# A change to a kernel

A Trainium2 kernel in raw Bass. Each change is traced through the code before it is run; then its result is given, and at the end why.

## The inputs

From the reference program:

~~~python
D_MODEL = 1024
BATCH = 1
SEQ = 512
DEPTH = 2
GRID_W = 64
CTX_LEN = 256
N_HEADS = 8
QK_NOPE = 64
QK_ROPE = 32
V_HEAD = 64
Q_LORA = 384
KV_LORA = 256
W_ATTN_IN = Q_LORA + KV_LORA + QK_ROPE
ATTN_SCALE = 1.0 / math.sqrt(QK_NOPE + QK_ROPE)
Q_BLOCK = 128
ROPE_THETA = 10000.0
FOURIER_GROUPS = 6
FOURIER_GROUP_W = 64
W_FOURIER = FOURIER_GROUPS * FOURIER_GROUP_W
SSM_GROUP_W = 16
SSM_GROUPS = 24
SSM_STATE = 64
W_SSM = SSM_GROUPS * SSM_GROUP_W
W_IN = W_ATTN_IN + W_FOURIER + W_SSM
N_BRANCH = 3
D_FF = 4 * D_MODEL
EPS = 1e-6
kernel_name = "hybrid_mla_fnet_s5_prefix_block"
~~~

The reference program's inputs, by name, type and shape:

~~~text
x: float32 [1, 512, 1024]
c: float32 [1, 1024]
ctx: float32 [1, 256, 1024]
c_ctx: float32 [1024]
ada_w: float32 [2, 1024, 6144]
ada_b: float32 [2, 6144]
ln1: float32 [2, 1024]
ln2: float32 [2, 1024]
w_in: float32 [2, 1024, 1440]
q_norm: float32 [2, 384]
w_uq: float32 [2, 384, 768]
kv_norm: float32 [2, 256]
w_ukv: float32 [2, 256, 1024]
ssm_a_re: float32 [2, 2, 24, 64]
ssm_a_im: float32 [2, 2, 24, 64]
ssm_log_step: float32 [2, 2, 24]
ssm_b_re: float32 [2, 2, 24, 64, 16]
ssm_b_im: float32 [2, 2, 24, 64, 16]
ssm_c_re: float32 [2, 2, 24, 16, 64]
ssm_c_im: float32 [2, 2, 24, 16, 64]
ssm_d: float32 [2, 384]
w_glu: float32 [2, 384, 384]
b_glu: float32 [2, 384]
w_br_attn: float32 [2, 512, 1024]
w_br_fourier: float32 [2, 384, 1024]
w_br_ssm: float32 [2, 384, 1024]
w_gate: float32 [2, 1024, 3072]
b_gate: float32 [2, 3072]
w_out: float32 [2, 1024, 1024]
w_mlp1: float32 [2, 1024, 4096]
w_mlp2: float32 [2, 4096, 1024]
final_norm: float32 [1024]
~~~

## The kernel

This version passes the check below. Parts that the changes do not touch are left out, as marked.

~~~python
from contextlib import ExitStack
import numpy as np
import concourse.bass as bass
from concourse import mybir
F32 = mybir.dt.float32
F32R = mybir.dt.float32r
ALU = mybir.AluOpType
ACT = mybir.ActivationFunctionType
AXX = mybir.AxisListType.X
P = 128
D = 1024
KD = D // P
LAT, CTX = 512, 256
TOK = LAT + CTX
DEPTH = 2
# ... lines 16 to 35 left out
EPS = 1e-6
N_IN, N_GATES, N_BRANCH, N_OUT, QUARTERS = 12, 24, 10, 8, 4
N_PAIRS = 4
GATES, BRANCHES = N_IN, N_IN + N_GATES + N_PAIRS
OUTS = BRANCHES + N_BRANCH
MLP = OUTS + N_OUT
N_TILES = MLP + QUARTERS * 16
ENDS = (2, 5, 9)
TURN = (0, 3, 1, 2)
VALUES_PAIR = (2, 3)
def slots(l):
    before, between = 16, 5 - (l == 0)
    gates = [("gate", k) for k in range(3 - 2 * l, N_GATES)]
    return (gates[:before - 1] + [("y", i) for i in range(3)] + gates[before - 1:before - 1 + between]
# ... lines 50 to 55 stand in the diff
ADA_AFTER = {3: 2, 4: 3}
DOT_SLOTS, DOT_AHEAD = 2, 6
ROW5 = ADA_TILES - KD
ROW5_FIRST = ADA_TILES
IN_TABLES, OUT_TABLES = (24, 25, 27, 28, 30, 31), (40, 41, 43, 44, 46, 47)
DOT_KINDS = ((0, 0, ROW5, KD, 2), (1, 0, ROW5, KD, 7), (1, 1, 0, 2 * KD, 11), (0, 1, 0, ADA_TILES, 20))
VECTORS_AT = (2, 7, 19)
def dot_plan():
    items, c, t, free = [], None, 0, 0
    for col, layer, first, n, start in DOT_KINDS:
        if col != c:
            items.append(("vector", col, VECTORS_AT[sum(i[0] == "vector" for i in items)]))
            c = col
        t, free = max(t, start), 0 if start > t else free
# ... lines 70 to 99 left out
        self.sem, self.book, self.new = sem, book, {}
        self.n, self.body, self.first = 0, None, 0
    def mark(self, key, by=1):
        self.n += by
        self.new[key] = (self.n, self.body)
        return by
    def at(self, key, turn=0):
        n, body = self.book.get(key, (1, None))
        if body is not None:
            n = turn * self.book["loop", body] + n
        return n
# ... lines 111 to 117 left out
def build(nc, A, out, book):
    ctx = ExitStack()
    with ctx:
        BASE = 1152
        EXTRA, CONST = BASE, BASE + 15744
        RING = CONST + 8640
        HREG = RING + (RAW_SLOTS + 2 * W_SLOTS) * KD * P * 4
        REST = HREG + 2 * KD * TOK * 4
        def at(name, off, shape, dt=F32):
            return nc.alloc_sbuf_tensor_at(name, shape, dt, offset=off)
# ... lines 128 to 148 left out
        gain = const("gain", [P, DEPTH, 2, KD, 2])
# ... lines 150 to 162 left out
        raw = at("raw", RING, [P, RAW_SLOTS, KD * P])
        whi = at("whi", RING + RAW_SLOTS * 4096, [P, W_SLOTS, KD * P], F32R)
        wlo = at("wlo", RING + (RAW_SLOTS + W_SLOTS) * 4096, [P, W_SLOTS, KD * P], F32R)
# ... lines 166 to 238 left out
        s5 = [Tables(), Tables()]
        L0, L1 = s5
# ... lines 241 to 244 left out
        L0.b_in = rest("b_in0", 16896, [P, 2, GROUPS, GP])
# ... lines 246 to 255 left out
        L1.b_in = rest("b_in1", W + 5120, [P, 2, GROUPS, GP])
# ... lines 257 to 274 left out
        ps = ctx.enter_context(nc.psum_tensor("ps", [P, 4, 1024], F32))
# ... lines 276 to 293 left out
        ada_turned = signal("ada_turned")
        ada_ready = signal("ada_ready")
# ... lines 296 to 305 left out
        prep_loaded = signal("prep_loaded")
        prep_c_loaded = signal("prep_c_loaded")
        prep_act = signal("prep_act")
        prep_dve = signal("prep_dve")
# ... lines 310 to 326 left out
        lo_ready = signal("lo_ready")
# ... lines 328 to 416 left out
        def product(pe, p, w, kts, xh, xl, n, first, last):
            ins = None
            for i, (kw, kx) in enumerate(kts):
                for j, (ww, xx) in enumerate(((whi, xh), (whi, xl), (wlo, xh))):
# ... lines 421 to 425 left out
        def high_step(pe, p, w, k, n):
            for ww in (whi, wlo):
                for h, a, b in halves_of(n):
                    pe.matmul(bank(p, h, a, b), ww[:, w % W_SLOTS, k * P:(k + 1) * P], hh[:, k, a:b],
                              start=(k == 0 and ww is whi), stop=False)
        def low_step(pe, p, w, k, n):
            for h, a, b in halves_of(n):
                ins = pe.matmul(bank(p, h, a, b), whi[:, w % W_SLOTS, k * P:(k + 1) * P], hl[:, k, a:b],
# ... lines 434 to 489 left out
        def pe_end(pe, key, n, w, xh, xl):
            for h in range(2):
                a, b = h * (n // 2), (h + 1) * (n // 2)
                for k in range(FULL, KD):
# ... lines 494 to 502 left out
                    for i in range(KD):
                        for j, (ww, xx) in enumerate(((whi, xh), (whi, xl), (wlo, xh))):
# ... lines 505 to 514 left out
        def pe_start(pe, key, n, w):
            pe.wait_ge(x_add.sem, x_add.at(added(key, KD - 2, 1)))
            for h in range(2):
                a, b = h * (n // 2), (h + 1) * (n // 2)
                for k in range(KD):
                    pe.wait_ge(hi_ready.sem, hi_ready.at((*key, k, h)))
                    for i in range(3):
                        if h == 0 and k == 0:
                            wait_w(pe, w + i)
                        for ww in (whi, wlo):
                            pe.matmul(half_bank_of(i, n, h), ww[:, (w + i) % W_SLOTS, k * P:(k + 1) * P], hh[:, k, a:b],
                                      start=(k == 0 and ww is whi), stop=False)
                    pe.wait_ge(lo_ready.sem, lo_ready.at((*key, k, h)))
                    for i in range(3):
                        ins = pe.matmul(half_bank_of(i, n, h), whi[:, (w + i) % W_SLOTS, k * P:(k + 1) * P], hl[:, k, a:b],
# ... lines 530 to 558 left out
        def pe_first(pe, s):
            i, u = divmod(s, 4)
            sums = first_home(i)[0]
            if u == 0 and i >= 2:
                pe.wait_ge(ada_row.sem, ada_row.at(("first", i - 2)))
                pe.wait_ge(ada_ready.sem, ada_ready.at(("gain", 0, 0, 2 * (i - 2))))
            pe.wait_ge(ada_full[s].sem, ada_full[s].at(s))
            for k in range(2):
                for j in range(2):
                    r = 32 * (2 * k + j)
                    ins = pe.matmul(sums[r:r + 32], svec[:, 2 * u + k, :], ada_first[s][:, 512 * k + 256 * j:512 * k + 256 * j + 256],
                                    start=(u == 0), stop=(u == 3))
            ins.then_inc(ada_used.sem, ada_used.mark(("first", s)))
        def pe_first_turn(pe, i):
            _, rows, o = first_home(i)
            if i == 0:
                pe.wait_ge(ones_ready.sem, ones_ready.at("pick"))
            pe.wait_ge(ada_row.sem, ada_row.at(("first", i)))
            for q in range(2):
                ins = pe.matmul(o[:, q], rows[:, q * P:(q + 1) * P], pick_two[:, :, :], start=True, stop=True, skip_group_check=True)
            ins.then_inc(ada_turned.sem, ada_turned.mark(("first", i)))
        def act_first_rows(act, i):
            sums, rows, _ = first_home(i)
            act.wait_ge(ada_used.sem, ada_used.at(("first", 4 * i + 3)))
            if i >= 2:
                act.wait_ge(ada_turned.sem, ada_turned.at(("first", i - 2)))
            act.copy(rows, sums).then_inc(ada_row.sem, ada_row.mark(("first", i)))
        def dve_first(dve, i):
            o = first_home(i)[2]
            dve.wait_ge(ada_turned.sem, ada_turned.at(("first", i)))
            dve.tensor_tensor(ada[:, 0, 4 * i:4 * i + 4, :].rearrange("p (j q) c -> p q j c", q=2), o,
                              ada_b[:, 0, 4 * i:4 * i + 4].rearrange("p (j q) -> p q j", q=2).unsqueeze(3).to_broadcast(
                                  [P, 2, 2, 2]), ALU.add).then_inc(ada_ready.sem, ada_ready.mark(("first", i)))
            dve.wait_ge(ada_ready.sem, ada_ready.at(("first", i)))
# ... lines 593 to 614 left out
        def dve_ada(dve, i):
# ... lines 616 to 618 left out
            dve.tensor_tensor(ada[:, l, 8 * b:8 * b + 8, :].rearrange("p (j q) c -> p q j c", q=2), o,
                              ada_b[:, l, 8 * b:8 * b + 8].rearrange("p (j q) -> p q j", q=2).unsqueeze(3).to_broadcast(
                                  [P, 2, 4, 2]), ALU.add).then_inc(ada_ready.sem, ada_ready.mark(i))
            dve.wait_ge(ada_ready.sem, ada_ready.at(i))
# ... lines 623 to 630 left out
        def dve_dot(dve, i):
# ... lines 632 to 638 left out
            if l == 0 and c and at_ % 2:
                dve.wait_ge(dot_used.sem, dot_used.at(i))
                dve.tensor_tensor(ada[:, 0, at_ - 1:at_ + 1, :], ada[:, 0, at_ - 1:at_ + 1, :],
                                  ada_b[:, 0, at_ - 1:at_ + 1].unsqueeze(2).to_broadcast([P, 2, 2]), ALU.add).then_inc(
                                      ada_ready.sem, ada_ready.mark(("row", at_)))
        def dve_dots_done(dve):
# ... lines 645 to 648 left out
            dve.tensor_tensor(ada[:, 1, two:, 0], ada[:, 1, two:, 0], ada_b[:, 1, two:], ALU.add).then_inc(
                ada_ready.sem, ada_ready.mark("dots"))
            dve.wait_ge(ada_ready.sem, ada_ready.at("dots"))
# ... lines 652 to 655 left out
        def dve_gain(dve, l, w, k0, k1, n):
            r0 = ada_tile((1, 4)[w], k0)
            dve.scalar_tensor_tensor(gain[:, l, w, k0:k1, 0:n], ada[:, l, r0:r0 + k1 - k0, 0:n], 1.0,
                                     ln[:, l, w, k0:k1].unsqueeze(2).to_broadcast([P, k1 - k0, n]),
                                     ALU.add, ALU.mult).then_inc(ada_ready.sem, ada_ready.mark(("gain", l, w, k0)))
            dve.wait_ge(ada_ready.sem, ada_ready.at(("gain", l, w, k0)))
        def first_gain_constant(dve, i):
            k0 = 2 * i
            dve.scalar_tensor_tensor(gain[:, 0, 0, k0:k0 + 2], ada_b[:, 0, 4 * i + 2:4 * i + 4].unsqueeze(2).to_broadcast([P, 2, 2]),
                                     1.0, ln[:, 0, 0, k0:k0 + 2].unsqueeze(2).to_broadcast([P, 2, 2]),
                                     ALU.add, ALU.mult).then_inc(ada_ready.sem, ada_ready.mark(("constant", i)))
        def first_gain(dve, i):
            k0 = 2 * i
            o = first_home(i)[2][:, :, 1]
            g = gain[:, 0, 0, k0:k0 + 2, :]
            dve.tensor_tensor(o, o, ln[:, 0, 0, k0:k0 + 2].unsqueeze(2).to_broadcast([P, 2, 2]), ALU.mult).then_inc(
                ada_ready.sem, ada_ready.mark(("scaled", i)))
            dve.wait_ge(ada_ready.sem, ada_ready.at(("scaled", i)))
            dve.tensor_tensor(g, o, g, ALU.add).then_inc(ada_ready.sem, ada_ready.mark(("gain", 0, 0, k0)))
            dve.wait_ge(ada_ready.sem, ada_ready.at(("gain", 0, 0, k0)))
# ... lines 676 to 679 left out
        def pe_half(pe, l, h):
            c = h // 2
            pe.wait_ge(prep_dve.sem, prep_dve.at((l, "bin", c)))
            if h >= 2:
                pe.wait_ge(prep_act.sem, prep_act.at((l, "bin", h - 2)))
            for j in range(2):
                for ri in range(2):
                    ins = pe.transpose(half_bank(l, h)[:, (2 * j + ri) * P:(2 * j + ri + 1) * P],
                                       s5[l].bin[c % len(s5[l].bin)][:, ri, 2 * (h % 2) + j].rearrange("p s q -> p (s q)"), ident[:, :])
            ins.then_inc(prep_pe.sem, prep_pe.mark((l, "bin", h)))
        def pe_kernels(pe, l, c):
            pe.wait_ge(prep_dve.sem, prep_dve.at((l, "out", c)))
# ... lines 692 to 695 left out
            o, cz = kernel_bank(l, c), s5[l].cz[c % len(s5[l].cz)]
            for d in range(2):
                for ri in range(2):
                    for j in range(SG):
                        ins = pe.matmul(o[32 * j:32 * j + GP, 112 - 112 * d:240 - 112 * d], s5[l].bbz[:, d, ri, SG * c + j, :],
# ... lines 701 to 718 left out
        def act_kernels(act, l, c):
# ... lines 720 to 723 left out
            act.copy(s5[l].vsb[:, u, :], kernel_bank(l, c)).then_inc(prep_act.sem, prep_act.mark((l, "v", c)))
        def store_outputs(sp, l, c):
            u = c % len(s5[l].cz)
            sp.wait_ge(prep_dve.sem, prep_dve.at((l, "out", c)))
            sp.dma_start(cout_d[l].rearrange("p (r g s) -> p r g s", r=2, g=GROUPS)[:, :, SG * c:SG * c + SG, :],
                         s5[l].cz[u][:, :, :, 1:CH + 1, :].rearrange("p r g a b -> p r g (a b)")).then_inc(
                             c_stored[u].sem, c_stored[u].mark((l, c), 16))
        def store_kernels(sp, l, c):
            u = c % 2
            sp.wait_ge(prep_act.sem, prep_act.at((l, "v", c)))
            for j in range(SG):
                v = s5[l].vsb[32 * j:32 * j + GP, u, 0:P]
# ... lines 736 to 738 left out
        def exponents(act, l):
            step_sizes(act, l)
            magnitudes(act, l)
            sines(act, l)
        def small(l, i):
            return rates[:, i, :] if l == 0 and i < 3 else s5[l].abuf[:, i, :]
        def step_sizes(act, l):
            if l:
                act.wait_ge(prep_loaded.sem, prep_loaded.at(l))
            act.activation(small(l, 3), small(l, 2), ACT.Exp).then_inc(prep_act.sem, prep_act.mark((l, "dt")))
        def magnitudes(act, l):
            abuf = s5[l].abuf
            act.wait_ge(prep_dve.sem, prep_dve.at((l, "dta")))
            act.activation(abuf[:, 6, :], abuf[:, 4, :], ACT.Exp).then_inc(prep_act.sem, prep_act.mark((l, "mag")))
        def sines(act, l):
            abuf = s5[l].abuf
            act.wait_ge(prep_dve.sem, prep_dve.at((l, "angle")))
            act.activation(abuf[:, 8, :], abuf[:, 7, :], ACT.Sin)
            act.activation(abuf[:, 9, :], abuf[:, 7, :], ACT.Sin, scale=0.5).then_inc(
                prep_act.sem, prep_act.mark((l, "sin")))
        def pe_layer(pe, l):
            n, ncl = (TOK, NC) if l == 0 else (LAT, NCL)
            t0 = l * N_TILES
            full = [(k, k) for k in range(KD)]
            def tile(i, p):
                wait_w(pe, t0 + i)
                product(pe, p, t0 + i, full, hh, hl, TOK if i < 6 else n, True, True).then_inc(
                    w_used.sem, w_used.mark(t0 + i))
            def first_tiles(tiles, k):
                pe.wait_ge(hi_ready.sem, hi_ready.at((l, 1, k)))
                for i in tiles:
                    high_step(pe, i, t0 + i, k, TOK)
                pe.wait_ge(lo_ready.sem, lo_ready.at((l, 1, k)))
                for i in tiles:
                    ins = low_step(pe, i, t0 + i, k, TOK)
                    if k == KD - 1:
                        ins.then_inc(w_used.sem, w_used.mark(t0 + i))
# ... lines 776 to 793 left out
                    pe.wait_ge(bu_dve.sem, bu_dve.at((l, q - 2)))
                for ri in range(2):
                    for j in range(4):
                        g = 4 * q + j
                        ins = pe.matmul(ps[:, p, ri * 512 + j * NC:ri * 512 + (j + 1) * NC], bint[:, g, ri, :],
                                        us[:, g, :], start=True, stop=True)
                ins.then_inc(bu_done.sem, bu_done.mark((l, q)))
            if l == 0:
                for i in range(2):
                    wait_w(pe, i)
                    for h, a, b in halves_of(TOK):
                        pe.wait_ge(hi_ready.sem, hi_ready.at((0, 1, 0) if h else "piece"))
                        for ww in (whi, wlo):
                            pe.matmul(bank(i, h, a, b), ww[:, i, 0:P], hh[:, 0, a:b], start=(ww is whi), stop=False)
# ... lines 808 to 829 stand in the diff
                    first_tiles(range(3), k)
                tile(3, 3)
                pe.wait_ge(in_dve.sem, in_dve.at((0, 1)))
                tile(4, 1)
                pe.wait_ge(in_dve.sem, in_dve.at((0, 2)))
                tile(5, 2)
                pe.wait_ge(in_act.sem, in_act.at((0, 3)))
                halves(0)
                pe.wait_ge(in_dve.sem, in_dve.at((0, 0)))
                tile(6, 0)
                halves(1)
                pe.wait_ge(in_act.sem, in_act.at((0, 4)))
                tile(7, 1)
                halves(2)
# ... lines 844 to 875 left out
            else:
                pe_start(pe, (1, 1), TOK, t0)
# ... lines 878 to 934 left out
            def project(p, h2, block, xs, m, first, last):
                w = (t0 + pair_tile(h2)) % W_SLOTS
                hi, lo = (v[:, w, block * P:block * P + P] for v in (whi, wlo))
# ... lines 938 to 941 left out
            def project_q(h2, j, kts=range(KQ), p=None):
                if j == 0 and kts[0] == 0:
                    wait_w(pe, t0 + pair_tile(h2))
# ... lines 945 to 948 left out
                if kts[-1] == KQ - 1:
                    if j:
                        ins.then_inc(w_used.sem, w_used.mark(t0 + pair_tile(h2)))
# ... lines 952 to 977 left out
            for s, (what, k) in enumerate(order):
# ... lines 979 to 1008 left out
                elif what == "key":
                    wait_w(pe, t0 + pair_tile(0))
# ... lines 1011 to 1014 left out
            def branch(seq):
# ... lines 1016 to 1029 left out
                for i, (xh, xl, k) in enumerate(xs):
                    b = 10 * m + first + i
                    t = t0 + BRANCHES + b // 8
# ... lines 1033 to 1123 left out
            w = t0 + OUTS
# ... lines 1125 to 1139 left out
            base = t0 + MLP
# ... lines 1141 to 1171 left out
                            pe_kernels(pe, 1, c)
            if l == 0:
                pe.wait_ge(dot_used.sem, dot_used.at(len(DOT_ITEMS) - 1))
                pe.wait_ge(prep_act.sem, prep_act.at((1, "v", S5_PARTS - 1)))
            pe_end(pe, (l + 1, 1), n, base + QUARTERS * 16 - 4, midh, midl)
        block = ctx.enter_context(nc.Block())
        @block.tensor
        def _(pe):
            pe.wait_ge(ones_ready.sem, ones_ready.at(1))
            pe.wait_ge(silu_ready.sem, silu_ready.at(0))
            for s in range(2):
                pe_first(pe, s)
            pe_first_sums(pe)
# ... lines 1185 to 1191 stand in the diff
            pe_spread(pe, (DEPTH, 1), LAT, 1)
        w_main = A["w_main"]
        n_all = DEPTH * N_TILES
        @block.sync
        def _(sp):
            def load_ada(step):
                if step < 8 * ADA_FIRST:
                    w, slot = ada_first[step], step
                else:
                    w, slot = ada_slot(step)
                sp.dma_start(w[:], A["ada_w"][step]).then_inc(ada_full[slot].sem, ada_full[slot].mark(step, 16))
            def load_w(t):
                if t >= RAW_SLOTS:
                    sp.wait_ge(w_split.sem, 2 * (t - RAW_SLOTS + 1))
                sp.dma_start(raw[:, t % RAW_SLOTS, :], w_main[t]).then_inc(raw_full[t % RAW_SLOTS].sem, 16)
            def load_dot(i):
                u, item = i % DOT_SLOTS, DOT_ITEMS[i]
                if item[0] == "vector":
                    v = A["c_rows"][item[1]]
                    src = bass.AP(v.tensor, v.offset, [(0, P), (1, D)])
                else:
                    src = A["ada_dot"][ROW5_FIRST + item[4] - ROW5 if item[3] == 0 else item[4]]
                sp.dma_start(dot_w[u][:], src).then_inc(dot_full[u].sem, dot_full[u].mark(i, 16))
            for j in range(4):
                sp.dma_start(x[:, 2 * j:2 * j + 2, :], A["x_t"][:, 2 * j:2 * j + 2, :]).then_inc(
# ... lines 1217 to 1249 left out
                        load_dot(i)
            for h in range(2):
                for k in range(0, KD, 1 + h):
                    sp.wait_ge(fin_ready.sem, fin_ready.at((k, h)))
                    sp.dma_start(out[:, k, 256 * h:256 * h + 256], xo[:, k, 256 * h:256 * h + 256]).then_inc(
                        out_stored.sem, out_stored.mark((k, h), 16))
            sp.wait_ge(out_stored.sem, out_stored.at((KD - 2, 1)))
        @block.gpsimd
        def _(pool):
            def split(t0, u, i):
                pool.wait_ge(raw_full[u % 2].sem, i * 32 + 16 * (u // 2 + 1))
                if t0:
                    pool.wait_ge(w_used.sem, i * 4 + (u - 3))
# ... lines 1263 to 1274 stand in the diff
            with pool.Fori(1, n_all // W_SLOTS) as i:
                for u in range(W_SLOTS):
                    split(True, u, i)
        def act_square(act, key, n, k, h=None):
            a, b = (0, n) if h is None else (h * (n // 2), (h + 1) * (n // 2))
            if key != (0, 1):
                act.wait_ge(x_add.sem, x_add.at(added(key, k, h)))
            elif k % 2 == 0:
                act.wait_ge(x_part[k // 2].sem, x_part[k // 2].at(0))
            if k >= 2:
                act.wait_ge(sq_used.sem, sq_used.at((key, max(k - 2, 1)) if h is None or k < FULL + 2 else (key, k - 2, h)))
            act.activation(sqt[:, k % 2, a:b], x[:, k, a:b], ACT.Square).then_inc(
                sq_ready.sem, sq_ready.mark((key, k) if h is None else (key, k, h)))
# ... lines 1288 to 1324 left out
                ins = act.activation(hh[:, k, a:b], nt_home(key, n, k, h)[:, c:c + b - a], ACT.Identity,
                                     bias=ada[:, l, at_, s:s + 1])
            ins.then_inc(hi_ready.sem, hi_ready.mark((*key, k, h)))
        def act_hi(act, l, w, n, k):
            at_ = ada_tile(0 if w == 1 else 3, k)
            pieces = (l, w, k) == (0, 1, 0)
            act.wait_ge(nt_ready.sem, nt_ready.at("piece" if pieces else (l, w, k)))
            for s, (a, b) in enumerate(spans(n)):
                if pieces and s:
                    act.wait_ge(nt_ready.sem, nt_ready.at((l, w, k)))
                ins = act.activation(hh[:, k, a:b], nt[:, k % 2, a:b], ACT.Identity, bias=ada[:, l, at_, s:s + 1])
                if pieces and s == 0:
                    ins.then_inc(hi_ready.sem, hi_ready.mark("piece"))
            ins.then_inc(hi_ready.sem, hi_ready.mark((l, w, k)))
# ... lines 1339 to 1351 stand in the diff
                load_c(act, 0)
            else:
                act_norm(act, (1, 1), TOK)
            if l == 0:
                act.wait_ge(lo_ready.sem, lo_ready.at((0, 1, KD - 1)))
            else:
                act.wait_ge(lo_ready.sem, lo_ready.at((1, 1, KD - 1, 1)))
                act.wait_ge(bin_stored.sem, bin_stored.at(S5_PARTS - 1))
                act.wait_ge(x_spilled.sem, x_spilled.at(l))
                for j in range(2):
                    act.wait_ge(c_stored[j].sem, c_stored[j].at((1, S5_PARTS - 2 + j)))
                    act.wait_ge(v_stored[j].sem, v_stored[j].at((1, S5_PARTS - 2 + j)))
                act.dma_start(bint[:].rearrange("p g r s -> p (g r s)"), bin_d).then_inc(
                    bint_in.sem, bint_in.mark(l, 16))
# ... lines 1366 to 1403 left out
            def load_transforms():
                for dst, src in ((dft_l, "dft_l"), (dft_c, "dft_c"), (c64, "c64")):
                    act.dma_start(dst[:], A[src]).then_inc(dft_in.sem, dft_in.mark(l, 16))
# ... lines 1407 to 1525 left out
            def states_late():
# ... lines 1527 to 1531 left out
                act.dma_start(wglu[:].rearrange("p k m -> p (k m)"), A["w_glu"][l]).then_inc(
# ... lines 1533 to 1555 left out
            for s, (what, k) in enumerate(order):
# ... lines 1557 to 1567 left out
                elif what == "gate":
# ... lines 1569 to 1574 left out
                    if s == glu0 - 2:
                        for i in range(3):
                            gelu_y(i)
                        act.dma_start(vws[0][:], A["w_v"][l, 0]).then_inc(vw_in[0].sem, vw_in[0].mark((l, 0), 16))
# ... lines 1579 to 1603 left out
            for h2 in range(4):
                if h2 < 3:
                    if h2:
                        act.wait_ge(v_done.sem, v_done.at((l, h2 - 1)))
                    act.dma_start(vws[(h2 + 1) % 2][:], A["w_v"][l, h2 + 1]).then_inc(
# ... lines 1609 to 1658 left out
            act.dma_start(x[:, :, :], A["x_t"] if l == 0 else x_d).then_inc(x_in.sem, x_in.mark(("out", l), 16))
# ... lines 1660 to 1666 left out
            act.wait_ge(lo_ready.sem, lo_ready.at((l, 2, KD - 1, 1)))
# ... lines 1668 to 1696 left out
        def load_ab(act, l):
            act.dma_start(s5[l].abuf[:, 0:3, :], A["ssm_a"][l]).then_inc(prep_loaded.sem, prep_loaded.mark((l, "a"), 16))
            act.dma_start(s5[l].b_in[:], A["ssm_b"][l]).then_inc(prep_loaded.sem, prep_loaded.mark(l, 16))
        def load_c(act, l):
            act.dma_start(s5[l].c_in[:], A["ssm_c"][l]).then_inc(prep_c_loaded.sem, prep_c_loaded.mark(l, 16))
        @block.scalar
        def _(act):
            act.dma_start(early[:], A["early"]).then_inc(early_in.sem, early_in.mark(0, 16))
            act.wait_ge(ones_ready.sem, ones_ready.at(1))
            act.activation(sm[:, 0:1], eps_col[:, 0:1], ACT.Silu).then_inc(silu_ready.sem, silu_ready.mark("table"))
            act.wait_ge(early_in.sem, early_in.at(0))
            act.activation(svec[:, :, 0:2], cvec, ACT.Silu).then_inc(silu_ready.sem, silu_ready.mark(0))
            for k in range(KD):
# ... lines 1710 to 1718 stand in the diff
            for k in range(1, KD, 2):
                act.wait_ge(fin_ready.sem, fin_ready.at((k, 1)))
                act.dma_start(out[:, k, LAT // 2:], xo[:, k, LAT // 2:]).then_inc(odd_stored.sem, odd_stored.mark(k, 16))
            act.wait_ge(odd_stored.sem, odd_stored.at(KD - 1))
        def add_squares(dve, key, k, n, h=None):
            a, b = (0, n) if h is None else (h * (n // 2), (h + 1) * (n // 2))
            dve.wait_ge(sq_ready.sem, sq_ready.at((key, k) if h is None else (key, k, h)))
            if k > 1:
                dve.wait_ge(sq_used.sem, sq_used.at((key, k - 1) if h is None or k == FULL else (key, k - 1, h)))
            if k:
                dve.tensor_tensor(sqa[:, a:b], sqt[:, 0, a:b] if k == 1 else sqa[:, a:b], sqt[:, k % 2, a:b],
                                  ALU.add).then_inc(sq_used.sem, sq_used.mark((key, k) if h is None else (key, k, h)))
        def first_invert(dve):
# ... lines 1732 to 1748 left out
        def normalised(dve, key, n, k, h):
# ... lines 1750 to 1757 left out
            if k >= 2:
                dve.wait_ge(lo_ready.sem, lo_ready.at((*key, k - 2, h)))
            for _, a, b, s in half_spans(n)[h]:
                c = a - h * (n // 2)
                ins = dve.scalar_tensor_tensor(nt_home(key, n, k, h)[:, c:c + b - a], x[:, k, a:b],
                                               gain[:, l, w - 1, k, s:s + 1], norm_bank(n, h)[:, c:c + b - a],
# ... lines 1764 to 1767 left out
        def low_half(dve, key, n, k, h):
# ... lines 1769 to 1773 left out
            for _, a, b, s in half_spans(n)[h]:
                c = a - h * (n // 2)
                ins = dve.scalar_tensor_tensor(hl[:, k, a:b], nt_home(key, n, k, h)[:, c:c + b - a], ada[:, l, at_, s:s + 1],
                                               hh[:, k, a:b].bitcast(F32), ALU.add, ALU.subtract)
            ins.then_inc(lo_ready.sem, lo_ready.mark((*key, k, h)))
# ... lines 1779 to 1815 left out
        def dve_norm(dve, l, w, n, first=0, last=KD):
            def lo(k):
                dve.wait_ge(hi_ready.sem, hi_ready.at((l, w, k)))
                at_ = ada_tile(0 if w == 1 else 3, k)
                for s, (a, b) in enumerate(spans(n)):
                    ins = dve.scalar_tensor_tensor(hl[:, k, a:b], nt[:, k % 2, a:b], ada[:, l, at_, s:s + 1],
                                                   hh[:, k, a:b].bitcast(F32), ALU.add, ALU.subtract)
                ins.then_inc(lo_ready.sem, lo_ready.mark((l, w, k)))
            dve.wait_ge(rstd_spread.sem, rstd_spread.at((l, w)))
            for k in range(first, last):
                if k >= 2:
                    dve.wait_ge(lo_ready.sem, lo_ready.at((l, w, k - 2)))
                for s, (a, b) in enumerate(spans(n)):
                    ins = dve.scalar_tensor_tensor(nt[:, k % 2, a:b], x[:, k, a:b], gain[:, l, w - 1, k, s:s + 1],
# ... lines 1830 to 1838 left out
                ropes.sem, ropes.mark((*key, 0)))
            dve.tensor_tensor(second[64:96, 0:n], src[96:128, 0:n], rope[96:128, 0:n], ALU.mult).then_inc(
                ropes.sem, ropes.mark((*key, 1)))
            dve.wait_ge(ropes.sem, ropes.at((*key, 1)))
            dve.tensor_tensor(part[64:96, 0:n], second[64:96, 0:n], part[64:96, 0:n], ALU.add).then_inc(
                ropes.sem, ropes.mark((*key, 2)))
        def dve_layer(dve, l):
            n, ncl = (TOK, NC) if l == 0 else (LAT, NCL)
            order = slots(l)
            def inputs(i):
                dve.wait_ge(w_used.sem, w_used.at(l * N_TILES + i))
                dve.tensor_copy(zs[:, i, :, :].rearrange("p s (h c) -> p s h c", h=2),
                                pair(i, TOK).rearrange("p h (c s) -> p s h c", s=CH)).then_inc(
# ... lines 1852 to 1863 stand in the diff
                for i in range(3):
                    inputs(i)
                table_rows(dve, 0)
                for c in range(S5_PARTS):
                    input_tables(dve, 0, c)
                dve.wait_ge(consts_in.sem, consts_in.at(0))
                dve.tensor_scalar(b_gate[:], b_gate[:], 0.5, None, ALU.mult).then_inc(
                    ada_ready.sem, ada_ready.mark("gate"))
                spread_inputs(dve, 0)
                for c in range(S5_PARTS):
                    output_tables(dve, 0, c)
                dve.tensor_copy(ones_r[:], ones[:]).then_inc(ones_ready.sem, ones_ready.mark(("rounded", 0)))
                dve.wait_ge(c_stored[0].sem, c_stored[0].at((0, 3)))
# ... lines 1877 to 1880 left out
            def square_low(j):
                m = TOK if j < KKV else n
                dve.wait_ge(sn_hi.sem, sn_hi.at((l, j)))
                dve.tensor_tensor(sq_lo[:, j, 0:m], sq_s[:, j, 0:m], sq_hi[j][:, 0:m].bitcast(F32),
                                  ALU.subtract).then_inc(sn_lo.sem, sn_lo.mark((l, j)))
            def scale(q, src, rs, kts, m):
                if q == 0:
                    dve.tensor_scalar(qkn[:, l, 0:KQ], qkn[:, l, 0:KQ], SCALE, None, ALU.mult).then_inc(
                        rstd_ready.sem, rstd_ready.mark((l, "gain")))
                    dve.wait_ge(rstd_ready.sem, rstd_ready.at((l, "gain")))
# ... lines 1891 to 1943 left out
            def fold(u):
                rows = FOLD_ROWS[u][1] - FOLD_ROWS[u][0]
                dve.wait_ge(fr_odd.sem, fr_odd.at((l, u)))
                for o, k, near, far in ((of[:, 2 * u], rows, ALU.subtract, ALU.add),
                                        (ob if u else of[:, 1], FOLD_TWINS[u], ALU.add, ALU.subtract)):
# ... lines 1949 to 1990 left out
            dve.tensor_tensor(kkl[0][64:96, :], kk[64:96, 1, :], kkh[64:96, 0, :].bitcast(F32), ALU.subtract).then_inc(
# ... lines 1992 to 2010 left out
            for k in range(KKV):
                dve.wait_ge(z_hi.sem, z_hi.at((l, 1, k)))
                dve.tensor_tensor(zkvl[k][:, :], zkv[:, k, :], zkvh[:, k, :].bitcast(F32), ALU.subtract).then_inc(
                    z_lo.sem, z_lo.mark((l, 1, k)))
            for k in range(KQ):
                dve.wait_ge(z_hi.sem, z_hi.at((l, 0, k)))
                dve.tensor_tensor(zql[:, k, 0:n], zq[:, k, 0:n], zqh[:, k, 0:n].bitcast(F32), ALU.subtract).then_inc(
# ... lines 2018 to 2027 left out
            def low_query(h2, j, p):
                dve.wait_ge(q_hi.sem, q_hi.at((l, h2, j)))
                dve.tensor_tensor(qql[j][:, 0:n], ps[:, p, 0:n], qqh[:, j, 0:n].bitcast(F32),
                                  ALU.subtract).then_inc(q_lo.sem, q_lo.mark((l, h2, j)))
            def low_keys(h2, j, p=2):
                dve.wait_ge(k_hi.sem, k_hi.at((l, h2, j)))
                dve.tensor_tensor(kkl[j][0:64, :], ps[64 * j:64 * j + 64, p, 0:TOK], kkh[0:64, j, :].bitcast(F32),
                                  ALU.subtract).then_inc(k_lo.sem, k_lo.mark((l, h2, j)))
# ... lines 2036 to 2044 left out
            for h2 in range(4):
# ... lines 2046 to 2056 left out
                for u, (j, b) in enumerate(units):
# ... lines 2058 to 2067 left out
                    if h2 == 2 and 5 <= u < 8:
                        dve.wait_ge(os_hi.sem, os_hi.at((l, u - 5)))
                        dve.tensor_tensor(osl[:, u - 5, 0:n], osm[:, u - 5, 0:n], osh[:, u - 5, 0:n].bitcast(F32),
                                          ALU.subtract).then_inc(os_lo.sem, os_lo.mark((l, u - 5)))
# ... lines 2072 to 2078 left out
                else:
                    for i in range(3):
                        dve.wait_ge(os_hi.sem, os_hi.at((l, 3 + i)))
                        dve.tensor_tensor(ofl[:, i, 0:n], of[:, i, 0:n], ofh[:, i, 0:n].bitcast(F32),
                                          ALU.subtract).then_inc(os_lo.sem, os_lo.mark((l, 3 + i)))
# ... lines 2084 to 2088 left out
                dve.tensor_tensor(oal[:, h2, 0:n], ps[:, 3, 0:n], oah[:, h2, 0:n].bitcast(F32),
                                                    ALU.subtract).then_inc(ol_ready.sem, ol_ready.mark((l, h2)))
            def split_low(m):
                dve.wait_ge(msplit_h.sem, msplit_h.at((l, m)))
                dve.scalar_tensor_tensor(ml[:, m, 0:n], mf[:, m % 2, 0:n], 0.5, mh[:, m, 0:n].bitcast(F32),
                                         ALU.mult, ALU.subtract).then_inc(msplit_l.sem, msplit_l.mark((l, m)))
# ... lines 2095 to 2136 left out
            dve.wait_ge(lo_ready.sem, lo_ready.at((l, 2, KD - 1, 1)))
            base = l * N_TILES + MLP
            for t in range(QUARTERS * 16 - 4):
                q, m = divmod(t, 16)
                if m < KD:
# ... lines 2142 to 2149 left out
                    dve.tensor_tensor(midl[:, m, 0:n], sq, midh[:, m, 0:n].bitcast(F32),
                                      ALU.subtract).then_inc(midl_ready.sem, midl_ready.mark((l, q, m)))
                else:
                    m -= KD
                    dve.wait_ge(w_used.sem, w_used.at(base + t))
                    if l == 0 and q == 0 and m % 2 == 0:
                        dve.wait_ge(ada_ready.sem, ada_ready.at(("row", ROW5 + m + 1)))
# ... lines 2157 to 2159 left out
                if l == 0:
                    if KD <= t < KD + 5:
                        (coefficients, powers, inverses, input_weights, table_rows)[t - KD](dve, 1)
# ... lines 2163 to 2175 left out
        def do(dve, ins, key):
            ins.then_inc(prep_dve.sem, prep_dve.mark(key))
            dve.wait_ge(prep_dve.sem, prep_dve.at(key))
# ... lines 2179 to 2189 left out
        def cmul(dve, o_re, o_im, xr, xi, yr, yi, ta, tb, negate=False, key=None):
            tt(dve, ta, xr, yr, ALU.mult)
            tt(dve, tb, xi, yi, ALU.mult)
            tt(dve, o_re, ta, tb, ALU.subtract)
            tt(dve, ta, xr, yi, ALU.mult)
            tt(dve, tb, xi, yr, ALU.mult)
            if negate:
                stt(dve, o_im, ta, -1.0, tb, ALU.mult, ALU.subtract, key)
            else:
                tt(dve, o_im, ta, tb, ALU.add, key)
        def coefficients(dve, l):
            a_re, a_im, dt_, dr, th, r, t = (small(l, i) for i in (0, 1, 3, 4, 5, 7, 11))
            if l:
                dve.wait_ge(prep_loaded.sem, prep_loaded.at(l))
            else:
                dve.wait_ge(early_in.sem, early_in.at(0))
            dve.wait_ge(prep_act.sem, prep_act.at((l, "dt")))
            tt(dve, th, dt_, a_im, ALU.mult)
            tt(dve, dr, dt_, a_re, ALU.mult, (l, "dta"))
            big, two_pi = 12582912.0, 2 * np.pi
            c1 = 6.28125
            c2 = float(np.float32(np.floor((two_pi - c1) * 2**20) / 2**20))
            c3 = float(np.float32(two_pi - c1 - c2))
            ts(dve, t, th, float(1 / two_pi), big, ALU.mult, ALU.add)
            ts(dve, t, t, big, None, ALU.subtract)
            stt(dve, r, t, -c1, th, ALU.mult, ALU.add)
            stt(dve, r, t, -c2, r, ALU.mult, ALU.add)
            stt(dve, r, t, -c3, r, ALU.mult, ALU.add)
            pi = float(np.nextafter(np.float32(np.pi), np.float32(0)))
            do(dve, dve.tensor_scalar(r, r, pi, -pi, ALU.min, ALU.max), (l, "angle"))
        def powers(dve, l):
            transition(dve, l)
            for by in (1, 2, 4):
                doubled(dve, l, by)
        def transition(dve, l):
            mag, s1, sh, cs, t = (small(l, i) for i in (6, 8, 9, 10, 11))
            pw8 = s5[l].pw8
            dve.wait_ge(prep_act.sem, prep_act.at((l, "mag")))
            dve.wait_ge(prep_act.sem, prep_act.at((l, "sin")))
            tt(dve, t, sh, sh, ALU.mult)
            ts(dve, cs, t, -2.0, 1.0, ALU.mult, ALU.add)
            do(dve, dve.memset(pw8[:, 0, 0, :], 1.0), (l, "one"))
            do(dve, dve.memset(pw8[:, 0, 1, :], 0.0), (l, "nought"))
            tt(dve, pw8[:, 1, 0, :], mag, cs, ALU.mult)
            tt(dve, pw8[:, 1, 1, :], mag, s1, ALU.mult)
        def doubled(dve, l, by):
            pw8, (t1, t2) = s5[l].pw8, s5[l].t_in
            src, dst, f = pw8[:, 1:1 + by], pw8[:, 1 + by:1 + 2 * by], pw8[:, by]
            br, bi = (f[:, c].unsqueeze(1).to_broadcast([P, by, GROUPS]) for c in range(2))
            ta, tb = (v[:, 0:by * GROUPS].rearrange("p (a b) -> p a b", b=GROUPS) for v in (t1, t2))
            cmul(dve, dst[:, :, 0], dst[:, :, 1], src[:, :, 0], src[:, :, 1], br, bi, ta, tb, False, (l, "power", by))
        def inverses(dve, l):
            a_re, a_im, t, u, ar1, wr, wi = (small(l, i) for i in (0, 1, 11, 12, 13, 14, 15))
            pw8 = s5[l].pw8
# ... lines 2244 to 2258 left out
            tt(dve, wi, wi, t, ALU.subtract)
            tt(dve, wi, wi, u, ALU.mult)
        def input_weights(dve, l):
            b_in, bb, (t1, t2) = s5[l].b_in, s5[l].bbz[:, 1], s5[l].t_in
            dve.wait_ge(prep_loaded.sem, prep_loaded.at(l))
            wrb, wib = (small(l, i).unsqueeze(2).to_broadcast([P, GROUPS, GP]) for i in (14, 15))
            ta, tb = (v[:, 0:GROUPS * GP].rearrange("p (a b) -> p a b", b=GP) for v in (t1, t2))
            cmul(dve, bb[:, 0], bb[:, 1], b_in[:, 0], b_in[:, 1], wrb, wib, ta, tb)
        def table_rows(dve, l):
            pw8, p_in, p_out = s5[l].pw8, s5[l].p_in, s5[l].p_out
# ... lines 2269 to 2274 left out
        def spread_inputs(dve, l):
            bbz = s5[l].bbz
# ... lines 2277 to 2286 left out
        def input_tables(dve, l, c):
            turns = len(s5[l].bin)
            if c >= turns:
                dve.wait_ge(prep_pe.sem, prep_pe.at((l, "bin", 2 * (c - turns) + 1)))
            wide(dve, s5[l].bbz[:, 1], s5[l].p_in, SG * c, CH, s5[l].bin[c % turns], s5[l].t_in, False, (l, "bin", c))
        def output_tables(dve, l, c):
            turns = len(s5[l].cz)
# ... lines 2294 to 2299 left out
                dve.wait_ge(prep_pe.sem, prep_pe.at((l, "v", c - turns)))
                dve.wait_ge(c_stored[u].sem, c_stored[u].at((l, c - turns)))
            wide(dve, s5[l].c_in, s5[l].p_out, SG * c, CH + 2, s5[l].cz[u], s5[l].t_out, True, (l, "out", c))
        @block.vector
        def _(dve):
            dve.memset(svec[:], 0.0).then_inc(ones_ready.sem, ones_ready.mark("svec"))
            dve.memset(ones[:], 1.0).then_inc(ones_ready.sem, ones_ready.mark(0))
            dve.memset(eps_col[:], EPS).then_inc(ones_ready.sem, ones_ready.mark(1))
            dve.wait_ge(ones_ready.sem, ones_ready.at(1))
            dve.wait_ge(early_in.sem, early_in.at(0))
            for i in range(4):
                first_gain_constant(dve, i)
            dve.tensor_tensor(pick_two[:, :, :], pick[:, 0:2], pick[:, 2:4], ALU.add).then_inc(
                ones_ready.sem, ones_ready.mark("pick"))
# ... lines 2314 to 2323 stand in the diff
            book[s.name] = s.new
def lay_out(inp):
    f = np.ascontiguousarray
    a = {k: np.asarray(v) for k, v in inp.items()}
    L = DEPTH
    rows = np.concatenate([a["x"][0], a["ctx"][0]], 0)
    t = {"x_t": f(rows.T.reshape(KD, P, TOK).transpose(1, 0, 2))}
    def tiles(w):
        k, m = w.shape
        return w.reshape(k // P, P, m // P, P).transpose(2, 1, 0, 3).reshape(m // P, P, k)
    def cols(v):
        return np.moveaxis(v.reshape(*v.shape[:-1], -1, P), -1, 0)
    order = np.argsort([ada_tile(r, k) for r in range(6) for k in range(KD)])
    aw = a["ada_w"][0].reshape(KD, P, ADA_TILES, P)[:, :, order].reshape(KD, P, ADA_BLOCKS, D)
# ... lines 2338 to 2389 left out
    t["ssm_b"] = f(np.stack([a[n].transpose(0, 1, 3, 2, 4).reshape(L, P, GROUPS, GP)
# ... lines 2391 to 2397 left out
        np.eye(P, dtype=np.float32))], 1))
# ... lines 2399 to 2433 left out
~~~

## The check

Each version is built for the chip and then run in the instruction-level simulator with its race detector on. The run must end, and the outputs must be finite and agree with the reference within bounds. A version can fail by a data race, a semaphore race, a deadlock, NaN or inf, wrong values, a read of memory that it has not written, or a refusal by the build. The simulator fills memory that was never written with NaN and refuses most reads of bytes that still belong to an earlier tile. The race detector takes semaphore waits and drains, with what follows from them, as order. Queue order serves between TensorE's matmuls and transposes, except in the row-tile case below; on another engine it does not order a compute instruction's write after an earlier compute instruction's read, whatever the distance. It also counts as data races, when nothing orders them, two engines on one PSUM bank and 32-partition quadrant, reads included; two matmuls from different row tiles of one tiling mode into one bank and quadrant; and two Pool instructions in which different Q7 cores both read or both write the same 16 partitions, the cores being counted from each operand's start partition. A wait on an engine's compute instruction covers its earlier compute instructions. Most reads of SBUF or PSUM bytes last written under another tensor's name are refused, padding included.

## Change 1, to the kernel above

~~~diff
--- before.py
+++ after.py
@@ -50,6 +50,7 @@
             + [("glu", o) for o in range(3)] + gates[before - 1 + between:]
             + [("key", 0), ("query", 0), ("query", 1)])
 RAW_SLOTS, W_SLOTS = 2, 4
+LO_PART = 256
 ADA_TILES = 48
 ADA_BLOCKS = ADA_TILES // 8
 ADA_FIRST, ADA_MIXER = 2, ADA_BLOCKS - 1
@@ -808,22 +809,14 @@
                 pe.wait_ge(lo_ready.sem, lo_ready.at((0, 1, 0)))
                 for i in range(2):
                     low_step(pe, i, i, 0, TOK)
-                for s in (4, 5):
-                    pe_first(pe, s)
-                first_tiles(range(2), 1)
-                for i in (1, 2):
-                    for s in range(4 * i + 2, 4 * i + 4):
-                        pe_first(pe, s)
-                    pe_first_turn(pe, i)
-                    first_tiles(range(2), 2 * i)
-                    for s in range(4 * i + 4, 4 * i + 6):
-                        pe_first(pe, s)
-                    first_tiles(range(2), 2 * i + 1)
-                for s in range(14, 16):
-                    pe_first(pe, s)
-                pe_first_turn(pe, 3)
+                for k in range(1, 6):
+                    if k % 2:
+                        pe_first_turn(pe, (k + 1) // 2)
+                    if k < 5:
+                        for s in range(2 * k + 6, 2 * k + 8):
+                            pe_first(pe, s)
+                    first_tiles(range(2), k)
                 wait_w(pe, 2)
-                pe.wait_ge(ada_ready.sem, ada_ready.at(("gain", 0, 0, 6)))
                 for k in range(6):
                     first_tiles((2,), k)
                 for k in range(6, KD):
@@ -1185,7 +1178,11 @@
             for s in range(2, 4):
                 pe_first(pe, s)
             pe_first_turn(pe, 0)
+            for s in range(4, 6):
+                pe_first(pe, s)
             pe_first_spread(pe)
+            for s in range(6, 8):
+                pe_first(pe, s)
             for l in range(DEPTH):
                 pe_layer(pe, l)
             pe_sums(pe, (DEPTH, 1), LAT, 1)
@@ -1263,12 +1260,16 @@
                 if not t0 and u == 0:
                     pool.wait_ge(sq_used.sem, sq_used.at(((0, 1), KD - 1)))
                 if not t0 and u == 2:
-                    pool.wait_ge(prep_dve.sem, prep_dve.at((0, "power", 2)))
+                    pool.wait_ge(lo_ready.sem, lo_ready.at((0, 1, 3)))
                 pool.sem_inc(w_turn.sem, 1)
                 pool.tensor_scalar(whi[:, u, :], raw[:, u % 2, :], 1.0, 0.0, ALU.mult, ALU.add).then_inc(
                     w_split.sem, 1)
                 pool.wait_ge(w_split.sem, i * 8 + (2 * u + 1))
-                pool.tensor_tensor(wlo[:, u, :], raw[:, u % 2, :], whi[:, u, :].bitcast(F32), ALU.subtract).then_inc(
+                c = KD * P - LO_PART if t0 or u >= 2 else 0
+                for a in range(0, c, LO_PART):
+                    pool.tensor_tensor(wlo[:, u, a:a + LO_PART], raw[:, u % 2, a:a + LO_PART],
+                                       whi[:, u, a:a + LO_PART].bitcast(F32), ALU.subtract)
+                pool.tensor_tensor(wlo[:, u, c:], raw[:, u % 2, c:], whi[:, u, c:].bitcast(F32), ALU.subtract).then_inc(
                     w_split.sem, 1)
             for u in range(W_SLOTS):
                 split(False, u, 0)
@@ -1339,13 +1340,21 @@
         def act_layer(act, l):
             n, ncl = (TOK, NC) if l == 0 else (LAT, NCL)
             if l == 0:
-                for i in range(4):
-                    if i:
-                        act_first_rows(act, i)
-                    if i == 2:
-                        act.dma_start(s5[0].b_in[:], A["ssm_b"][0]).then_inc(prep_loaded.sem, prep_loaded.mark(0, 16))
-                    for k in range(2 * i, 2 * i + 2):
-                        act_hi(act, 0, 1, TOK, k)
+                act_hi(act, 0, 1, TOK, 0)
+                act_first_rows(act, 1)
+                act_hi(act, 0, 1, TOK, 1)
+                act_first_rows(act, 2)
+                for k in range(2, 4):
+                    act_hi(act, 0, 1, TOK, k)
+                step_sizes(act, 0)
+                magnitudes(act, 0)
+                act_first_rows(act, 3)
+                act.dma_start(s5[0].b_in[:], A["ssm_b"][0]).then_inc(prep_loaded.sem, prep_loaded.mark(0, 16))
+                for k in range(4, 6):
+                    act_hi(act, 0, 1, TOK, k)
+                sines(act, 0)
+                for k in range(6, KD):
+                    act_hi(act, 0, 1, TOK, k)
                 for dst, name in ((b_gate, "b_gate"), (qkn, "qkn"), (b_glu, "b_glu"), (ssm_d, "ssm_d"),
                                   (fnorm, "fnorm"), (rope, "rope")):
                     act.dma_start(dst[:], A[name]).then_inc(consts_in.sem, consts_in.mark(0, 16))
@@ -1710,9 +1719,6 @@
                 act_square(act, (0, 1), TOK, k)
             act_first_root(act)
             act_first_rows(act, 0)
-            step_sizes(act, 0)
-            magnitudes(act, 0)
-            sines(act, 0)
             for l in range(DEPTH):
                 act_layer(act, l)
             act_norm(act, (DEPTH, 1), LAT)
@@ -1852,12 +1858,15 @@
                     in_dve.sem, in_dve.mark((l, i)))
             if l == 0:
                 for i in range(4):
-                    if i:
-                        dve_first(dve, i)
-                        first_gain(dve, i)
+                    dve_first(dve, i)
+                    first_gain(dve, i)
                     dve_norm(dve, 0, 1, TOK, 2 * i, 2 * i + 2)
-                    if i in (0, 1):
-                        doubled(dve, 0, i + 1)
+                    if i == 1:
+                        coefficients(dve, 0)
+                    if i == 2:
+                        transition(dve, 0)
+                doubled(dve, 0, 1)
+                doubled(dve, 0, 2)
                 doubled(dve, 0, 4)
                 inverses(dve, 0)
                 input_weights(dve, 0)
@@ -2314,10 +2323,6 @@
             for k in range(1, KD):
                 add_squares(dve, (0, 1), k, TOK)
             first_invert(dve)
-            dve_first(dve, 0)
-            first_gain(dve, 0)
-            coefficients(dve, 0)
-            transition(dve, 0)
             for l in range(DEPTH):
                 dve_layer(dve, l)
         for s in signals:
~~~

### Trace

1. The diff in order.
- `LO_PART = 256`, a constant.
- `pe_layer`, l == 0: a loop over k = 1..5 replaces the old interleave of `pe_first`, `pe_first_turn` and `first_tiles`. `pe.wait_ge(ada_ready.sem, ada_ready.at(("gain", 0, 0, 6)))` before tile 2 is removed. This touches `first_home` PSUM and `bank(0..2, ...)`.
- Tensor block: `pe_first` steps 4, 5 go before `pe_first_spread`, and 6, 7 after it.
- `split`: at u == 2 the wait on `prep_dve` "power" 2 becomes `lo_ready` (0,1,3). The `wlo` subtraction is cut into pieces.
- `act_layer`: hi tiles, `act_first_rows`, `step_sizes`, `magnitudes`, `sines` and the `b_in` DMA are reordered. The three exponent calls leave the scalar block.
- `dve_layer`: `dve_first(0)` and `first_gain(0)` enter the loop, `coefficients` follows i == 1, `transition` follows i == 2, and the doublings come last. The same calls leave the vector block.

2. `split` counts. For t0 or u >= 2, c = 1024 - 256 = 768, so a = 0, 256, 512, and the last piece is 768:1024. That covers all 1024 columns. For u = 0, 1, c = 0 and one piece covers everything. Only the last piece increments, so each turn still adds 2 to `w_split`, and the wait `i * 8 + (2 * u + 1)` holds. The pieces write disjoint columns and all start at partition 0, so each Q7 core keeps its own partitions. A wait on the last piece covers the earlier ones. The operands are SBUF, which Pool may use.

3. Can the new Pool wait hang? `lo_ready` (0,1,3) comes from `dve_norm` at i == 1. That needs hi 2 and 3 from ACT and `ada_turned` ("first", 1) from PE. PE reaches `wait_w(pe, 2)` only after k = 5, so nothing before it needs slot 2. No cycle arises here. Does the lost "power" wait expose aliased memory? `doubled(dve, 0, 4)` used the same `pw8` and `t_in` after that wait in the old code, so it did not protect those tensors. Their addresses are left out.

4. Deadlock trace. PE issues steps 0-7 and turn 0 before the layer.
- ACT: hi 0, then rows 1 (needs `ada_used` of step 7, already issued), hi 1, then rows 2 (needs step 11).
- PE at k = 1: turn 1, then steps 8, 9. Step 8 needs row 0 and gain 0, and DVE gives gain 0 at i = 0. Then tiles k = 1, which need hi 1 and lo 1.
- PE at k = 2: steps 10, 11, so rows 2 is released, and hi 2 and hi 3 follow.
- PE at k = 3: turn 2, then steps 12, 13, needing row 1 and gain 2. DVE gives gain 2 at i = 1.
- PE at k = 4: steps 14, 15 precede `first_tiles(range(2), 4)`, so rows 3 is released before hi 4 is needed.
- PE at k = 5: turn 3 waits for row 3, then tiles k = 5.
All 16 steps and 4 turns occur exactly once, and no link points backwards.

5. Exponent chain. DVE `coefficients` after i == 1 waits for `prep_act` "dt", which ACT issues after hi 3. `magnitudes` waits for "dta" from `coefficients`. `sines` waits for "angle" and stands after hi 5. `transition` waits for "mag" and "sin" after norm 4, 5, and DVE needs nothing later than hi 5 to get there. The chain closes. `b_in` is still loaded before `input_weights`, which waits on `prep_loaded`.

6. The removed "gain" 6 wait: what does it protect? `first_gain(dve, 3)` reads and writes `o = first_home(3)[2]`, and `dve_first(dve, 3)` reads that `o`. `pe_first_turn` writes `o` by matmul, so it is PSUM, as are the `sums`. The body of `first_home` is left out, so its bank must be inferred.
- `ps` is [P, 4, 1024] fp32, 8 banks of 512. Tiles 0 and 1 hold open accumulations in pairs 0 and 1, banks 0-3.
- A `start=True` matmul clears the written bits over the whole bank on the quadrants it writes, as the Trainium skill's PSUM page states. Turns and first sums run between k steps of tiles 0 and 1, so they cannot share banks 0-3.
- The norm's spread covers 768 columns, hence two banks, and DVE reads it for k = 6, 7 after gain 6. Tile 2, in pair 2 (banks 4, 5), could start right after gain 6 in the passing code, so the spread is not in pair 2. That leaves pair 3, banks 6, 7.
- The homes likely lie in banks 4 and 5, which is what a wait for gain 6 just before tile 2 would guard.

7. Does another line order tile 2 after `first_gain(dve, 3)`? Tile 2 at k = 0 calls `high_step(pe, 2, 2, 0, TOK)` with `start=(k == 0 and ww is whi)`, writing both halves of pair 2, banks 4 and 5, on all partitions. The waits before it:
- `first_tiles(range(2), 5)` waits for hi 5 and lo 5. DVE makes lo 5 inside `dve_norm(dve, 0, 1, TOK, 4, 6)` at i = 2, before `transition`, `dve_first(dve, 3)` and `first_gain(dve, 3)`.
- `wait_w(pe, 2)` follows Pool's slot 2, which rests on lo 3, earlier still.
- `first_tiles((2,), k)` for k = 0..5 waits on hi and lo of 0..5, already met.
The first wait implying gain 6 is hi 6, after six k steps of tile 2.

8. Is turn 3 itself a shield? PE issues `pe_first_turn(pe, 3)` at k = 5, and DVE waits for `ada_turned` ("first", 3), which orders the turn before the DVE read. Nothing orders the DVE read before PE's later write. `transition` also waits on `sines`, which ACT issues after hi 5, so DVE tends to reach `dve_first(dve, 3)` late. The matmuls can overlap its accesses to `o` or overwrite `o` first.

9. Remaining place: steps 4, 5 write home 1's sums before `pe_first_spread`. Whether `pe_first_sums` shares that bank with an ACT or DVE reader is in left out lines, so nothing is concluded.

10. Weighing. No hang, bad count or illegal operand was found. The forecast is a data race in PSUM banks 4/5 between tile 2's first matmuls and DVE's `dve_first(dve, 3)` / `first_gain(dve, 3)`. It is unordered on every schedule. Wrong gains for k = 6, 7 would be its consequence, met later. The remaining doubt is the unseen `first_home`.

Verdict before the run: it fails with a data race (chance of passing: 10 in 100).

### Result

The version failed with a data race.

~~~text
PsumBankConflict: PSUM bank conflict (core 0): DVE READ(ps) and the earlier PE WRITE(ps) both use PSUM bank 5, partitions 0-31, and nothing orders them: the earlier instruction is PE instruction #164 and engine DVE is only synchronized with PE instructions through #140.
Prior Instruction I-424 :  PE Matmult out=[dt.float32@ps_set+2560:[[4096, 128], [1, 384]]] in=[dt.float32r@hl_71_set+1152:[[6144, 128], [1, 384]], dt.float32r@whi_68_set+2176:[[4096, 128], [1, 128]]] start_tensor_calc=False stop_tensor_calc=False tile_size=(128, 128) tile_position=(0, 0) 
Current Instruction I-15731 : DVE TensorTensor wait:S[ada_turned]>=4 out=[dt.float32@ada_52_set+24:[[192, 128], [2, 2], [4, 2], [1, 2]]] in=[dt.float32@ps_set+2816:[[4096, 128], [1, 8]], dt.float32@early_49_set+124:[[368, 128], [1, 2], [2, 2], [0, 2]]] op=AluOpType.add  update:S[ada_ready]++1
~~~

## Trying a fix

Steps 6 to 8 found this: PE #164 is `low_step` of tile 2 at k = 1, second half, bank 5 (ps+2560). The DVE add at ps+2816, waiting for `ada_turned` >= 4, is `dve_first(dve, 3)`. The removed gain 6 wait must precede tile 2.

~~~diff
--- before.py
+++ after.py
@@ -818,4 +818,5 @@
                     first_tiles(range(2), k)
                 wait_w(pe, 2)
+                pe.wait_ge(ada_ready.sem, ada_ready.at(("gain", 0, 0, 6)))
                 for k in range(6):
                     first_tiles((2,), k)
~~~

Gain 6 is marked after `dve_first(dve, 3)` and the last access to `o` in `first_gain(dve, 3)`, so tile 2 then follows them all. No cycle arises: turn 3 and tiles k = 5 are already issued, and `sines` needs only hi 5 and "angle". The wait adds no increment. What remains is a fault hidden in left-out memory, such as an alias exposed by the new Pool wait or the moved exponent calls, which weighs moderately. Chance of passing: 80 in 100.

The patched version passed the check.

The run confirms that the restored wait orders tile 2 behind `first_gain(dve, 3)`; it does not show which banks the left-out `first_home` gives to the other homes, and the patched version was not run on a chip. The patch cures the fault. It gives up the overlap of tile 2's first matmuls with the last gain and undoes one line of the change. The printed code shows no second place to mend.

## Why change 1 failed

TensorE and VectorE may not be in one PSUM bank and quadrant without an order between them. The rule comes from the check and from the Trainium skill's PSUM page, which describes collisions as errors with wrong data. A chip can be harmed too, depending on when the accesses fall: the two engines can collide in the bank, or tile 2's `start` matmul can overwrite `o` before it is read. Before the change, PE's wait for gain 6 protected these lines.

The trace in hindsight. The forecast of a data race was right, for the right cause. Steps 6 and 7 decided it: they asked what the removed wait guarded and found that PE's remaining waits reach only hi and lo 5.

Step 6 placed the homes in banks 4 and 5 by inference, since `first_home` is left out. The message confirms bank 5 for the turned result of i = 3 and does not show the other homes or the norm's bank. The patched version keeps the split pieces, the early `pe_first` calls and the reordered exponents, so in the simulator the doubts of steps 3 and 9 did not turn into failures.

To carry over. When a change drops a wait before a matmul, find which accesses by other engines to the same PSUM bank and quadrant that wait covered. Then check that what remains orders their last access before the first matmul into that bank and quadrant, since a wait after that matmul comes too late.
